# A change to a kernel

A Trainium2 kernel in Tile. Each change is traced through the code before it is run; then its result is given, and at the end why.

## The inputs

From the reference program:

~~~python
D_MODEL = 1024
BATCH = 1
SEQ = 1024
DEPTH = 2
S5_WIDTH = D_MODEL // 2
S5_GROUP = 16
S5_GROUPS = S5_WIDTH // S5_GROUP
S5_STATE = 64
DT_MIN = 0.001
DT_MAX = 0.1
HEAD_DIM = 64
N_Q_HEADS = 8
N_KV_HEADS = 2
Q_PER_KV = N_Q_HEADS // N_KV_HEADS
ATT_WIDTH = N_Q_HEADS * HEAD_DIM
KV_WIDTH = N_KV_HEADS * HEAD_DIM
WINDOW = 128
BLOCK = 128
NUM_BUCKETS = 32
MAX_DISTANCE = 128
D_FF = ((8 * D_MODEL // 3 + 255) // 256) * 256
RMS_EPS = 1e-6
NEG_INF = -1e30
IN_WIDTH = S5_WIDTH + ATT_WIDTH + 2 * KV_WIDTH + 2 * D_MODEL
kernel_name = "hybrid_s5_swa_gated_encoder"
_drawn_inputs = setup_inputs
def setup_inputs(seed: int = 0) -> dict:
    key = jax.random.key(seed)
    ks = jax.random.split(key, 24)
    f32 = jnp.float32
    nrm = lambda k, shape, s: jax.random.normal(k, shape, f32) * s
    G, P, H = S5_GROUPS, S5_STATE, S5_GROUP
    lam_im = jnp.broadcast_to(math.pi * jnp.arange(P, dtype=f32), (DEPTH, 2, G, P))
    return {
        "x": jax.random.normal(ks[0], (BATCH, SEQ, D_MODEL), f32),
        "norm1_g": 1.0 + nrm(ks[1], (DEPTH, D_MODEL), 0.02),
        "norm2_g": 1.0 + nrm(ks[2], (DEPTH, D_MODEL), 0.02),
        "final_g": 1.0 + nrm(ks[3], (D_MODEL,), 0.02),
        "w_in": nrm(ks[4], (DEPTH, D_MODEL, IN_WIDTH), D_MODEL ** -0.5),
        "s5_lambda_re": -0.5 + nrm(ks[5], (DEPTH, 2, G, P), 0.01),
        "s5_lambda_im": lam_im + nrm(ks[6], (DEPTH, 2, G, P), 0.01),
        "s5_log_dt": jax.random.uniform(ks[7], (DEPTH, 2, G), f32, math.log(DT_MIN), math.log(DT_MAX)),
        "s5_b_re": nrm(ks[8], (DEPTH, 2, G, P, H), (2 * H) ** -0.5),
        "s5_b_im": nrm(ks[9], (DEPTH, 2, G, P, H), (2 * H) ** -0.5),
        "s5_c_re": nrm(ks[10], (DEPTH, 2, G, H, P), P ** -0.5),
        "s5_c_im": nrm(ks[11], (DEPTH, 2, G, H, P), P ** -0.5),
        "s5_d": nrm(ks[12], (DEPTH, S5_WIDTH), 1.0),
        "s5_w_glu": nrm(ks[13], (DEPTH, S5_WIDTH, S5_WIDTH), S5_WIDTH ** -0.5),
        "attn_sink": nrm(ks[14], (DEPTH, N_Q_HEADS), 0.1),
        "rel_bias": nrm(ks[15], (NUM_BUCKETS, N_Q_HEADS), 0.1),
        "w_branch_a": nrm(ks[16], (DEPTH, S5_WIDTH, D_MODEL), S5_WIDTH ** -0.5),
        "w_branch_b": nrm(ks[17], (DEPTH, ATT_WIDTH, D_MODEL), ATT_WIDTH ** -0.5),
        "w_out": nrm(ks[18], (DEPTH, D_MODEL, D_MODEL), D_MODEL ** -0.5),
        "ffn_w_gate": nrm(ks[19], (DEPTH, D_MODEL, D_FF), D_MODEL ** -0.5),
        "ffn_w_up": nrm(ks[20], (DEPTH, D_MODEL, D_FF), D_MODEL ** -0.5),
        "ffn_w_down": nrm(ks[21], (DEPTH, D_FF, D_MODEL), D_FF ** -0.5),
    }
def setup_inputs(seed=0):
    import zlib
    import numpy as np
    out = dict(_drawn_inputs(seed))
    spreads = {}
    factors = {'norm1_g': 7.339,
     'norm2_g': 2.683,
     'final_g': 3.003,
     's5_lambda_re': 8.0,
     'attn_sink': 8.0,
     'rel_bias': 7.718}
    for name, (base, spread) in spreads.items():
        noise = np.random.default_rng([zlib.crc32(name.encode()), seed]).standard_normal(out[name].shape)
        drawn = base * np.exp(spread * noise) if base else spread * noise
        out[name] = __import__('jax').numpy.asarray(drawn.astype(out[name].dtype))
    for name, factor in factors.items():
        out[name] = (out[name] * factor).astype(out[name].dtype)
    return out
~~~

## The kernel

This version passes the check below. Parts that the changes do not touch are left out, as marked.

~~~python
import math
import numpy as np
import concourse.bass as bass
import concourse.tile as tile
from concourse import mybir
F32 = mybir.dt.float32
F32R = mybir.dt.float32r
I32 = mybir.dt.int32
AF = mybir.ActivationFunctionType
ALU = mybir.AluOpType
ADD, SUB, MUL = ALU.add, ALU.subtract, ALU.mult
PSUM = bass.MemoryType.PSUM
# ... lines 13 to 15 left out
DM = 1024
KT = DM // P
HC = 512
DEPTH = 2
NPAIR = 16
NFF = 22
# ... lines 22 to 27 left out
M_U, M_Q, M_K, M_V, M_GA, M_GB = 0, 4, 8, 9, 10, 18
# ... lines 29 to 40 left out
W_BUFS = 3
# ... lines 42 to 45 left out
    def __init__(self, src, n, slots=False):
        self.src, self.n, self.slots = src, n, slots
# ... lines 48 to 51 left out
        self.src = quad.src[0]
        self.hi = self.lo = None
class Quad:
    def __init__(self, src1, src2):
        self.src = (src1, src2)
        self.raw = [None, None]
        self.a, self.b, self.c, self.d, self.e = (QuadPart(self, k) for k in "abcde")
# ... lines 59 to 68 left out
class Trunk:
# ... lines 70 to 74 left out
    def A(self, name, dt=F32):
        return self.pa.tile([P, HC], dt, tag="a", name=name)
    def PS(self, name):
        return self.pp.tile([P, HC], F32, tag="p", name=name)
    def split(self, src, name):
        hi, lo = self.A(name + "h", F32R), self.A(name + "l", F32R)
        self.nc.scalar.copy(hi, src)
        self.nc.vector.tensor_tensor(lo, src, hi.bitcast(F32), SUB)
        return hi, lo
# ... lines 84 to 95 left out
    def quad_part(self, g):
        nc, V, q = self.nc, self.nc.vector, g.quad
        r1, r2 = q.raw
        lo, up = slice(0, HC), slice(HC, DM)
        if g.kind == "a":
            src = r1
        elif g.kind == "b":
            src = self.pw.tile([P, DM], F32, tag="sm", name="sm", bufs=1)
# ... lines 104 to 107 left out
        elif g.kind == "c":
            src = self.A("s3")
            V.tensor_tensor(src, r1[:, lo], r2[:, lo], SUB)
        else:
            src = r2[:, up] if g.kind == "d" else q.s4
# ... lines 113 to 118 left out
    def parts(self, g):
# ... lines 120 to 124 left out
        else:
            g.hi = self.pw.tile([P, DM], F32R, tag="whi", name="whi", bufs=W_BUFS)
            g.lo = self.pw.tile([P, DM], F32R, tag="wlo", name="wlo", bufs=W_BUFS)
        nc.scalar.copy(g.hi[:, :n], g.raw[:, :n])
        nc.vector.tensor_tensor(g.lo[:, :n], g.raw[:, :n], g.hi[:, :n].bitcast(F32), SUB)
    def chain(self, ps, g, off, xs, part=None):
# ... lines 131 to 140 left out
    def piece(self, ps, g, off, xs, start):
        from functools import partial
        mm = partial(self.nc.tensor.matmul, skip_group_check=not start)
        for k, (xh, xl) in enumerate(xs):
            s = off + k * P
            wh, wl = g.hi[:, s:s + P], g.lo[:, s:s + P]
            mm(ps, lhsT=wh, rhs=xh, start=start and k == 0, stop=False)
            mm(ps, lhsT=wh, rhs=xl, start=False, stop=False)
            mm(ps, lhsT=wl, rhs=xh, start=False, stop=k == len(xs) - 1)
# ... lines 150 to 153 left out
        for i, (_, gs) in enumerate(self.seq):
# ... lines 155 to 161 left out
        for i, (fn, gs) in enumerate(self.seq):
# ... lines 163 to 227 left out
    def bias_tile(self, head):
        b = self.A(f"bias{head}")
        src = bass.AP(tensor=self.brow.tensor, offset=self.brow.offset + head * HC, ap=[[1, P], [1, 384]])
        self.nc.sync.dma_start(b[:, 0:384], src)
        return b
    def square_acc(self, x, acc, first, eng=None):
# ... lines 234 to 251 left out
        V = Later(nc.vector)
# ... lines 253 to 255 left out
        for _ in range(3):
# ... lines 257 to 272 left out
    def normed(self, x, h, gi, name, out, keep=None):
        nc = self.nc
        ys = {}
        for m in range(KT + 1):
            if m < KT:
                ys[m] = self.A("y")
                nc.vector.scalar_tensor_tensor(ys[m], x(m), self.gains[:, gi, m:m + 1], self.r[h], MUL, MUL)
            if m:
                y = ys.pop(m - 1)
                out[m - 1] = self.split(y, name)
                if keep is not None:
# ... lines 284 to 286 left out
    def first_half(self, h):
        nc = self.nc
        xs = []
        for m in range(KT):
            x = self.A("x")
            nc.sync.dma_start(x, self.t["xt"][m, h])
            xs.append(x)
        return xs
    def first_pair(self, h, m, x):
        nc, g = self.nc, self.gains[:, 0, m:m + 1]
        hi, lo = self.A("xgh", F32R), self.A("xgl", F32R)
        nc.scalar.activation(hi, x, AF.Copy, scale=g)
        nc.vector.scalar_tensor_tensor(lo, x, g, hi.bitcast(F32), MUL, SUB)
        self.xg[h][m] = (hi, lo)
    def s5_scalars(self):
        nc = self.nc
        V = self.later = Later(nc.vector)
# ... lines 304 to 310 left out
        def tmp():
            return pool.pop()
        def exp(out, x):
# ... lines 314 to 317 left out
            V.tensor_scalar(k, k, MAGIC, None, SUB)
# ... lines 319 to 338 left out
        V.tensor_scalar(k, k, MAGIC, None, SUB)
# ... lines 340 to 353 left out
        V.tensor_scalar(r, r, MAGIC, None, SUB)
        V.tensor_tensor(k, k, r, SUB)
# ... lines 356 to 369 left out
        V.tensor_scalar(nr, ar, 1.0, None, SUB)
# ... lines 371 to 380 left out
        V.tensor_tensor(a, a, b, SUB)
        V.tensor_tensor(ci, a, den, MUL)
        self.keep = keep
        self.sp = [[[self.pd.tile([P, HC], F32, name=f"sp{l}_{q}_{k}") for k in range(3)] for q in range(NPAIR)]
                   for l in range(DEPTH)]
        self.ed = [[self.pd.tile([P, 240], F32, name=f"ed{l}_{q}") for q in range(4)] for l in range(DEPTH)]
    def cmul(self, outr, outi, xr, xi, yr, yi, t):
        V = self.nc.vector
        V.tensor_tensor(outr, xr, yr, MUL)
        V.tensor_tensor(t, xi, yi, MUL)
        V.tensor_tensor(outr, outr, t, SUB)
# ... lines 392 to 395 left out
    def steps(gen, n):
        return [(lambda: next(gen, None),) for _ in range(n)]
    def s5_layer_scalars(self, l):
        nc, V = self.nc, self.nc.vector
# ... lines 400 to 427 left out
        PB, PX, PC = self.A("PB"), self.A("PX"), self.A("PC")
        for ri, s in ((0, pr), (1, pi)):
            sv = s[:, 0:9 * D].rearrange("p (k d q) -> p d q k", d=2, q=NPAIR)
            vb, vx = (t.rearrange("p (d q j r) -> p d q j r", d=2, q=NPAIR, r=2) for t in (PB, PX))
            vc = PC.rearrange("p (r d q j) -> p r d q j", r=2, d=2, q=NPAIR)[:, ri]
            for d, b, c in ((0, sv[:, 0, :, 7::-1], sv[:, 0, :, 1:9]), (1, sv[:, 1, :, 0:8], sv[:, 1, :, 8:0:-1])):
                nc.scalar.copy(vb[:, d, :, :, ri], b)
                nc.scalar.activation(vx[:, d, :, :, 1 - ri], b, AF.Copy, scale=-1.0 if ri else 1.0)
                nc.scalar.copy(vc[:, d], c)
# ... lines 437 to 445 left out
        for tc_, ts_, kc, ks, lv in ((v(E2c), v(E2s), 5, 8, 4), (e1[:, 0], e1[:, 1], 6, 9, 2)):
            pc_, ps_ = K[:, kc, sl], K[:, ks, sl]
# ... lines 448 to 460 left out
        for c in range(2):
            nc.scalar.copy(ea[:, 0, :, c], e1[:, c])
            nc.scalar.activation(ea[:, 1, :, 1 - c], e1[:, c], AF.Copy, scale=-1.0 if c else 1.0)
        self.prep = dict(Br=Br, Bi=Bi, Cr=Cr, Ci=Ci, PB=PB, PX=PX, PC=PC, E2c=E2c, E2s=E2s, EA=EA)
    def s5_prep_items(self, l):
# ... lines 466 to 469 left out
        for q, g in enumerate(gens):
            run = self.steps(g, 4)
            out += run[0:2]
            cost += [2.1, 2.1]
            if len(pe) == PE_BEHIND:
                out.append(pe.pop(0))
                cost.append(0.3)
            out.append(run[2])
            cost.append(2.1 if l or q < TB_EARLY else 0)
            pe.append(run[3])
        return out + pe, cost + [0.3] * len(pe)
    def s5_table(self, l, q):
        nc, p = self.nc, self.prep
        S4 = [P, 2, 8, 16]
        TB, tmp = self.A("TB"), self.A("tt")
# ... lines 485 to 489 left out
        V = nc.vector
# ... lines 491 to 494 left out
        nc.scalar.copy(t[:, :, :, 64:], half)
# ... lines 496 to 498 left out
    def s5_table_early(self, l, q):
        self.nc.gpsimd.dma_start(self.sp[l][q][2], self.s5_table(l, q))
    def s5_prep_pair(self, l, q):
        nc, V, p = self.nc, self.nc.vector, self.prep
# ... lines 503 to 505 left out
        sp = self.sp[l][q]
# ... lines 507 to 520 left out
        if q % 4 == 0:
# ... lines 522 to 524 left out
            for r, src in ((0, p["Br"]), (1, p["Bi"])):
                sv = src.rearrange("p (d q h) -> p q d h", d=2, q=NPAIR)[:, q:q + 4]
                for g in range(2):
                    nc.scalar.copy(bd[64 * g:64 * g + 64, r, g], sv[64 * g:64 * g + 64])
# ... lines 529 to 539 left out
        V.tensor_tensor(o[:, :, 1], o[:, :, 1], t1, SUB)
        for g in range(2):
            dst = bass.AP(tensor=sp[1].tensor, offset=sp[1].offset + g * 256, ap=[[HC, 64], [64 * HC, 2], [1, 256]])
# ... lines 543 to 547 left out
        ps = self.PS("pswb")
# ... lines 549 to 552 left out
        nc.scalar.copy(WBT, ps)
        nc.gpsimd.dma_start(sp[0], WBT)
# ... lines 555 to 558 left out
        self.taps.append((BD.rearrange("p (q d r m) -> p q d r m", q=4, d=2, r=2)[:, i],
                          CA.rearrange("p (r d c) -> p d r c", d=2, r=2), cc))
        if i == 3:
            self.psE = self.PS("psE")
            for d, dst, win in ((1, slice(0, 112), slice(16, 128)), (0, slice(128, 240), slice(0, 112))):
                for r in range(2):
                    for k, (bd, ca, _) in enumerate(self.taps):
                        nc.tensor.matmul(self.psE[32 * k:32 * k + 32, dst], lhsT=bd[:, d, r], rhs=ca[:, d, r, win],
                                         start=r == 0, stop=r == 1)
            for n, (d, r) in enumerate(((0, 0), (0, 1), (1, 0), (1, 1))):
                for k, (bd, _, cc) in enumerate(self.taps):
                    nc.tensor.matmul(self.psE[32 * k:32 * k + 32, 112:128], lhsT=bd[:, d, r], rhs=cc[r][:, d],
                                     start=n == 0, stop=n == 3)
        if i == 3:
            es = self.A("es")
            nc.scalar.copy(es[:, 0:240], self.psE[:, 0:240])
            qq = l * 4 + q // 4
            V.scalar_tensor_tensor(es[:, 112:128], self.m16, self.s5d[:, qq:qq + 1], es[:, 112:128], MUL, ADD)
            nc.gpsimd.dma_start(self.ed[l][q // 4], es[:, 0:240])
# ... lines 578 to 585 stand in the diff
        def half(h):
            def run(part=None):
                if part != 1:
                    st[h] = self.PS(f"pj{m}")
                self.chain(st[h], g, 0, (xs or self.hn)[h], part)
                if apart is None and part != 0:
                    done(h, st[h])
            return run
        if apart is not None:
            apart.extend([(lambda: done(0, st[0]),), (lambda: done(1, st[1]),)])
# ... lines 596 to 599 left out
    def natural(self, ps, h, dst, scale=1.0, rev=False, r=None):
        pv = ps.rearrange("p (j n) -> p j n", j=4)
        for T in range(2):
            o = dst[T][:, ::-1] if rev else dst[T]
            o = o.rearrange("p (n j) -> p j n", j=8)[:, 4 * h:4 * h + 4]
            w = slice(64 * T, 64 * T + 64)
            if r is None:
# ... lines 607 to 610 left out
    def tile_kv(self, l, m, store, xs=None):
        def done(h, ps):
            if h == 0:
                store.extend([self.A("kv0"), self.A("kv1")])
            self.natural(ps, h, store, r=xs and self.r)
        return self.proj(l, m, done, xs)
    def key_tiles(self, kn, kv, T):
        kk = self.kt[kv, T] = self.A(f"kk{kv}{T}")
        for o in (slice(0, 64), slice(64, 128)):
            self.nc.scalar.copy(kk[o], kn[T][64 * kv:64 * kv + 64])
    def value_tiles(self, vn):
        nc = self.nc
        for T in range(2):
            pt = self.PS("vt")
            for b in range(4):
                nc.tensor.transpose(pt[:, b * P:(b + 1) * P], vn[T][:, b * P:(b + 1) * P], self.ident)
            self.vt.append(self.A("vt"))
            nc.scalar.copy(self.vt[T], pt)
    def tile_q(self, l, i, xs=None):
        st = {}
        def done(h, ps):
            if h == 0:
                st["qn"] = [self.A("qn0"), self.A("qn1")]
            qn = st["qn"]
            self.natural(ps, h, qn, 0.125, rev=True, r=xs and self.r)
            if h == 0:
                return
            for T in range(2):
                self.qt[i, T] = qn[T]
        return self.proj(l, M_Q + i, done, xs)
    def tile_u(self, l, i):
        nc = self.nc
        def done(h, ps):
            u = self.A("u")
            nc.scalar.copy(u, ps)
            nc.gpsimd.dma_start(self.ud[i][:, 4 * h:4 * h + 4, :], u.rearrange("p (j n) -> p j n", j=4))
        return self.proj(l, M_U + i, done)
    def tile_gate(self, l, m0, i, store):
        nc = self.nc
        def done(h, ps):
            th = self.A(f"th{h}")
            nc.scalar.activation(th, ps, AF.Tanh, scale=0.5)
            store[i, h] = self.pd.tile([P, HC], F32, name=f"g{l}_{m0}_{i}_{h}")
            nc.gpsimd.dma_start(store[i, h], th)
        return self.proj(l, m0 + i, done)
    def att_scores(self, l, kv, b):
        nc, V = self.nc, self.nc.vector
        k0, k1 = max(b - 1, 0), min(b + 2, 8)
        n = (k1 - k0) * P
# ... lines 660 to 664 left out
        spans = [(a, min(k1, (a // 4 + 1) * 4)) for a in range(k0, k1) if a == k0 or a % 4 == 0]
        for i in range(2):
            pss = [self.PS("s") for _ in range(2)]
            q = self.qt[2 * kv + i, Tq]
            for a, e in spans:
                for j, ps in enumerate(pss):
                    r = slice(64 * j, 64 * j + 64)
                    nc.tensor.matmul(ps[:, (a - k0) * P:(e - k0) * P], lhsT=q[r, (3 - oq) * P:(4 - oq) * P],
                                     rhs=self.kt[kv, a // 4][r, (a % 4) * P:(a % 4 + e - a) * P], start=a == k0, stop=e == k1)
            for j, ps in enumerate(pss):
                h = 2 * i + j
                hd = 4 * kv + h
# ... lines 677 to 679 left out
                ex.append(x)
# ... lines 681 to 683 left out
        V.tensor_tensor(es, nm, self.sink[:, l, 4 * kv:4 * kv + 4], ADD)
        nc.scalar.activation(es, es, AF.Exp)
        return ex, k0, k1, sm
    def att_scale(self, l, kv, ex, k0, k1, sm):
        nc, V = self.nc, self.nc.vector
        n = (k1 - k0) * P
# ... lines 690 to 694 left out
    def att_transpose(self, ex, k0, k1):
        nc = self.nc
        out = []
        for k in range(k1 - k0):
            ps = self.PS("pt")
            for h in range(4):
                nc.tensor.transpose(ps[:, h * P:(h + 1) * P], ex[h][:, k * P:(k + 1) * P], self.ident)
            out.append(self.A("p"))
            nc.scalar.copy(out[k], ps)
        return out
    def att_values(self, kv, b, pt, k0, k1):
        nc = self.nc
        ps = self.PS("pv")
        n = k1 - k0
        for k in range(n):
            vb = k0 + k
            v = self.vt[vb // 4][:, vb % 4 * P + 64 * kv:vb % 4 * P + 64 * kv + 64]
# ... lines 712 to 715 left out
        T, o = divmod(b, 4)
        if o == 0:
            for i in range(2):
                self.yb[2 * kv + i, T] = self.A(f"yb{kv}{i}")
        for i in range(2):
            nc.vector.tensor_copy(self.yb[2 * kv + i, T][:, (3 - o) * P:(4 - o) * P], ps[:, i * P:(i + 1) * P])
    def att_pairs(self, kv):
        nc = self.nc
        for i in range(2):
            kt = 2 * kv + i
            for h in range(2):
                hi, lo = self.A(f"ybh{kt}", F32R), self.A(f"ybl{kt}", F32R)
                for T in range(2):
                    s = self.yb[kt, T][:, ::-1].rearrange("p (n j) -> p j n", j=8)[:, 4 * h:4 * h + 4]
                    w = slice(64 * T, 64 * T + 64)
                    ho = hi.rearrange("p (j n) -> p j n", j=4)[:, :, w]
                    lw = lo.rearrange("p (j n) -> p j n", j=4)[:, :, w]
                    nc.scalar.copy(ho, s)
                    nc.vector.tensor_tensor(lw, s, ho.bitcast(F32), SUB)
                self.ybp[h][kt] = (hi, lo)
    def bias_load(self, kv):
        for h in range(4 * kv, 4 * kv + 4):
# ... lines 738 to 744 stand in the diff
            self.att_scale(l, u // 8, *stage[u])
        def transpose(u):
            ex, k0, k1, _ = stage[u]
            stage[u] = (self.att_transpose(ex, k0, k1), k0, k1)
        def values(u):
            self.att_values(u // 8, u % 8, *stage.pop(u))
        taken = 0
        for i in range(18):
            want = min(len(fill), round(per * (i + 1)) + max(0, i - 15))
            self.add(fill[taken:want])
            taken = max(taken, want)
            if i < 16:
                self.item(lambda u=i: scores(u))
            if l == 0 and 0 <= i - 1 < TB_MID - TB_EARLY:
                self.item(lambda q=TB_EARLY + i - 1: self.s5_table_early(0, q))
            if 0 <= i - 2 < 16:
                self.item(lambda u=i - 2: values(u))
            if 0 <= i - 1 < 16:
                self.item(lambda u=i - 1: transpose(u))
            if i < 16:
                self.item(lambda u=i: scale(u))
# ... lines 766 to 772 stand in the diff
        nc = self.nc
        st = {}
        for k, nm in enumerate(("wbt", "ca", "tb")):
            if l == 0 and k == 2 and q >= TB_MID:
                st[nm] = self.s5_table(l, q)
                continue
            st[nm] = self.A("s5" + nm)
            nc.sync.dma_start(st[nm], self.sp[l][q][k])
        uk = self.A("s5uk")
        m, o = divmod(q, 4)
        ut = self.ud[m]
        src = bass.AP(tensor=ut.tensor, offset=ut.offset + 32 * o * 1024, ap=[[128, P], [16 * 1024, 2], [1, P]])
        nc.sync.dma_start(uk[:, 0:256].rearrange("p (g n) -> p g n", g=2), src)
        ed = self.ed[l][m]
        for g in range(2):
            src = bass.AP(tensor=ed.tensor, offset=ed.offset + (32 * o + 16 * g) * 240 + 112,
                          ap=[[240, 16], [-16, 8], [1, 128]])
            nc.sync.dma_start(uk[:, 256 + g * P:256 + (g + 1) * P], src)
        st["uk"] = uk
        return st
    def s5_states(self, l, q, st):
        nc, V = self.nc, self.nc.vector
        ps = self.PS("s5x")
# ... lines 796 to 814 left out
        V.tensor_tensor(av[:, :, 1], av[:, :, 1], bv[:, :, 1], SUB)
# ... lines 816 to 826 left out
        V.tensor_tensor(Sv[:, :, 0], Sv[:, :, 0], bv[:, :, 0], SUB)
        V.tensor_tensor(Sv[:, :, 1], Sv[:, :, 1], bv[:, :, 1], ADD)
        SG = self.A("s5sg")
        for g in range(2):
            for r in range(2):
                nc.scalar.copy(SG[64 * r:64 * r + 64, g * 256:(g + 1) * 256].rearrange("p (d n) -> p d n", d=2),
                               Sv[64 * g:64 * g + 64, :, r])
        st["S"] = SG
    def s5_output(self, l, i, st):
        nc = self.nc
        ys = self.PS("s5y")
        for k in range(2):
# ... lines 839 to 841 left out
            for g in range(2):
                y = ys[:, (2 * g + k) * P:(2 * g + k + 1) * P]
# ... lines 844 to 848 left out
        nc.scalar.activation(t, ys, AF.Square, scale=math.sqrt(0.044715))
        for k in range(2):
            st.pop(2 * i + k)
        st["y", i] = ys, t
    def s5_gelu(self, i, st):
        nc, V = self.nc, self.nc.vector
        ys, t = st["y", i]
        w = self.A("s5w")
        V.scalar_tensor_tensor(w, t, 1.0, ys, ADD, MUL)
        nc.scalar.activation(t, w, AF.Tanh, scale=math.sqrt(2.0 / math.pi))
    def s5_store(self, i, st):
        nc = self.nc
        ys, t = st.pop(("y", i))
        m, o = divmod(2 * i, 4)
        zt = self.zd[m]
        nc.vector.scalar_tensor_tensor(t, t, 1.0, ys, ADD, MUL)
# ... lines 865 to 876 left out
    def s5_items(self, l, fill, per):
        st = self.s5_st
        fill = list(fill)
        taken = [0]
        N = NPAIR // 2
        def filler(x):
            want = max(taken[0], min(len(fill), round(per * x)))
            self.add(fill[taken[0]:want])
            taken[0] = want
        def load(q):
            st[q] = self.s5_load(l, q)
        for i in range(N + 4 - S5_LEAD):
            j, o = i + S5_LEAD - 1, i + S5_LEAD - 3
            on, out, end, more = S5_LEAD <= j < N, 0 <= o < N, 0 <= o - 1 < N, j + 1 < N
            if end:
                self.item(lambda i=o - 1: self.s5_store(i, st))
            if out:
                self.item(lambda i=o: self.s5_output(l, i, st))
            if on:
                self.item(lambda q=2 * j: self.s5_states(l, q, st[q]))
            if more:
                self.item(lambda q=2 * j + 2: load(q))
            filler(i + 0.5)
            if on:
                self.item(lambda q=2 * j + 1: self.s5_states(l, q, st[q]))
            if out:
                self.item(lambda i=o: self.s5_gelu(i, st))
            if more:
                self.item(lambda q=2 * j + 3: load(q))
            filler(i + 1)
        return fill[taken[0]:]
    def pair_weights(self, name, l, i):
        return Granule(self.t[name][l, i].rearrange("p m k c -> p (m k c)"), DM)
    def branch_items(self, l, name, xs, ths, done):
# ... lines 911 to 913 left out
        def fetch(k):
            if k < 16 and k not in ld:
                ld[k] = [self.A("thr") for _ in ths]
                for t, th in zip(ld[k], ths):
                    self.nc.sync.dma_start(t, th[order[k]])
        gs = [self.pair_weights(name, l, i) for i in range(4)]
        for k, (m, h) in enumerate(order):
            def run(k=k, m=m, h=h, g=gs[m // 2]):
                for j in range(k, k + 3):
                    fetch(j)
                ps = self.PS("br")
                self.chain(ps, g, (m % 2) * HC, xs(h))
                done(m, h, ps, *ld.pop(k))
            out.append((run, gs[m // 2]))
        return out
    def glu_items(self, l):
        nc, V = self.nc, self.nc.vector
# ... lines 931 to 938 left out
        def pairs(k):
            for h in range(2):
                zp[h][k] = self.split(z[k, h], f"zp{k}")
        def run(h, m):
            ps = self.PS("glu")
            self.chain(ps, gs[m // 2], (m % 2) * HC, zp[h])
            t = self.A("gt")
            nc.scalar.activation(t, ps, AF.Tanh, scale=0.25)
            V.scalar_tensor_tensor(t, t, 1.0, z[m, h], ADD, MUL)
            hi, lo = self.A(f"yah{m}", F32R), self.A(f"yal{m}", F32R)
            nc.scalar.activation(hi, t, AF.Copy, scale=0.25)
            V.scalar_tensor_tensor(lo, t, 0.25, hi.bitcast(F32), MUL, SUB)
            self.ya[h][m] = (hi, lo)
        for h in range(2):
            for m in range(4):
                out.append((lambda h=h, m=m: run(h, m), gs[m // 2]))
# ... lines 955 to 960 stand in the diff
        self.acc = [None, None]
        self.hn2 = [[None] * KT, [None] * KT]
        src = self.t["xt"] if l == 0 else self.hs
        pst = {}
        def run(m, h, g, part=None):
            if part != 1:
                x = self.h2[m, h] = self.A("h2")
                nc.sync.dma_start(x, src[m, h])
                pst[m, h] = self.PS("wo")
            ps, x = pst[m, h], self.h2[m, h]
            self.chain(ps, g, 0, self.mg[h], part)
            if part == 0:
                return
            V.tensor_tensor(x, x, ps, ADD)
            nc.gpsimd.dma_start(self.hs[m, h], x)
            if m == 0:
                self.acc[h] = self.A(f"sqb{h}")
            self.square_acc(x, self.acc[h], m == 0)
# ... lines 979 to 981 left out
        items = [((lambda part=None, m=m, h=h: run(m, h, gs[m], part)), gs[m]) for m, h in order]
        return items
    def norm_parts(self, h, name, gi=None, x=None, dst=None, keep=None):
        st = {}
        def apply():
            if "gen" not in st:
                dst()[h] = [None] * KT
                st["gen"] = self.normed(x, h, gi, name, dst()[h], keep)
            next(st["gen"], None)
        return [(lambda: st.__setitem__(0, self.rstd_a(self.acc[h])),),
                (lambda: self.r.__setitem__(h, self.rstd_b(st[0], f"{name}{h}")),)] + [(apply,)] * 4
    @staticmethod
    def halves(run):
        return [(lambda: run[0](0),) + run[1:], (lambda: run[0](1),) + run[1:]]
    def ffn_items(self, l, fill, head):
        nc, V = self.nc, self.nc.vector
# ... lines 998 to 1001 left out
        early = quads < 4
        ys = {} if early else None
        hx = {}
        def gate(f, h, g, st, part=None):
            if part != 1:
                st[h, "g"] = self.PS("fg")
            self.chain(st[h, "g"], g, 0, self.hn2[h], part)
# ... lines 1009 to 1011 left out
        def up(f, h, g, st, part=None):
            if part != 1:
                st[h, "u"] = self.PS("fu")
            self.chain(st[h, "u"], g, 0, self.hn2[h], part)
        def up_out(f, h, st):
# ... lines 1017 to 1019 left out
            ff[h][f] = self.split(s, f"ff{f % 6}")
        def down(gi, m, h, g):
            f0, n = groups[gi]
            if gi < last:
                ps = self.PS("dn")
                self.chain(ps, g, 0, [ff[h][f] for f in range(f0, f0 + n)])
                t = self.A("dx")
                nc.scalar.copy(t, ps)
# ... lines 1028 to 1030 left out
            for at in orders[gi][k:k + 3]:
                if at not in hx:
                    hx[at] = self.A("h2")
                    nc.sync.dma_start(hx[at], self.hs[at])
            self.h2[m, h] = hx.pop((m, h))
            ps = self.PS("dn")
            self.chain(ps, g, 0, [ff[h][f] for f in range(f0, f0 + n)])
            x = self.h2[m, h]
            V.tensor_tensor(x, x, ps, ADD)
            if m == 0:
                self.acc[h] = self.A(f"sqc{h}")
            self.square_acc(x, self.acc[h], m == 0)
            if l == 0:
                nc.gpsimd.dma_start(self.hs[m, h], x)
        n0, n1 = (self.norm_parts(h, "rf", 2 * l + 1, lambda m, h=h: self.h2[m, h], lambda: self.hn2, ys) for h in range(2))
        main = []
# ... lines 1047 to 1082 stand in the diff
            def second():
                b["u2"] = self.A("qu")
                V.tensor_tensor(b["u2"], b["p1"], b["y"], ADD)
            def gate0():
                b["s0"] = self.A("ts")
                nc.scalar.activation(b["s0"], b["x"], AF.Tanh, scale=0.5)
            def third():
                V.tensor_tensor(b["p1"], b["p1"], b["y"], ADD)
                b["c22"] = self.A("qc")
                V.tensor_tensor(b["c22"], b["p1"], b["v"], ADD)
            def half0():
                s = b["s0"]
                V.scalar_tensor_tensor(s, s, 1.0, b["x"], ADD, MUL)
                V.tensor_tensor(b["p1"], b["p1"], b["w"], ADD)
                V.scalar_tensor_tensor(s, b["p1"], 0.5, s, MUL, MUL)
                ff[0][f] = self.split(s, "ffa")
            def gate1():
                V.tensor_tensor(b["u2"], b["u2"], b["v"], ADD)
                b["s1"] = self.A("ts")
                nc.scalar.activation(b["s1"], b["u2"], AF.Tanh, scale=0.5)
            def half1():
                s = b["s1"]
                V.scalar_tensor_tensor(s, s, 1.0, b["u2"], ADD, MUL)
                V.scalar_tensor_tensor(s, b["c22"], 0.5, s, MUL, MUL)
                ff[1][f] = self.split(s, "ffb")
            return p, [(fn,) for fn in (first, second, gate0, third, half0, gate1, half1)]
        for f in range(min(NFF, quads)):
            gg = Granule(self.t["w_gate"][l, f].rearrange("p k c -> p (k c)"), DM)
            gu = Granule(self.t["w_up"][l, f].rearrange("p k c -> p (k c)"), DM)
# ... lines 1112 to 1116 left out
            blocks.append((G, go, U, uo))
        made = {f: quad_items(f) for f in range(quads, NFF)}
        orders = {}
        for gi, (f0, n) in enumerate(groups):
            for f in range(f0, f0 + n):
                if f in made:
                    p, e = made[f]
# ... lines 1124 to 1126 left out
                    if f + 1 < f0 + n:
                        main += [made[f + 1][0][0]]
# ... lines 1129 to 1131 left out
                if f == 0:
                    G1, go1, U1, uo1 = blocks[1]
                    a, b, c = (self.halves(x) for x in head[-3:])
                    g, u = self.halves(G[0]), self.halves(U[0])
                    main += head[:-3] + [a[0], n0[0], a[1], b[0], n0[1], n0[2], b[1], n0[3], c[0], n0[4], n0[5], c[1],
                                         g[0], n1[0], g[1], go[0], u[0], n1[1], n1[2], u[1], n1[3], n1[4], G1[0], n1[5],
# ... lines 1138 to 1142 left out
            if gi == last:
                def start_next():
                    self.acc = [None, None]
                main.append((start_next,))
# ... lines 1147 to 1151 left out
            if f0 + n == quads:
                if early:
                    extra = [(lambda j=j: sums(j),) for j in range(4)] + \
                            [(lambda j=j, k=k: sum_pairs(j, k),) for k in (1, 0, 2, 3) for j in range(4)]
                else:
                    extra = [it for j in range(4) for it in
                             [(lambda j=j: sums(j),)] + [(lambda j=j, k=k: sum_pairs(j, k),) for k in (1, 0, 2, 3)]]
                w = 4 if early else 12
# ... lines 1160 to 1163 left out
        if fill:
            a = len(head) + 12
            b = fill_end
            main = main[:a] + self.mix(main[a:b], *fill) + main[b:]
        return main
    def build(self):
        nc, V = self.nc, self.nc.vector
        self.hs = self.pd.tile([KT, 2, P, HC], F32, name="hs")
        self.hn = [[None] * KT, [None] * KT]
        self.acc, self.r = [None, None], [None, None]
        xs = {}
        self.xg = [[None] * KT, [None] * KT]
        self.gains = self.pc.tile([P, 5, KT], F32, name="gains")
        def square(h, m):
            if m == 0:
                self.acc[h] = self.A(f"sqa{h}")
            self.square_acc(xs[h][m], self.acc[h], m == 0)
        def start():
# ... lines 1182 to 1184 left out
            xs[0] = self.first_half(0)
            self.fetch_to(2)
            xs[1] = self.first_half(1)
# ... lines 1188 to 1190 left out
            for h in range(2):
                self.ahead(h + 1)
                for m in range(KT):
                    self.first_pair(h, m, xs[h][m])
        self.item(start)
        tail = []
        for l in range(DEPTH):
# ... lines 1198 to 1205 left out
            kn, vn = [], []
            first = None if l else self.xg
            kc, ke = self.two(self.tile_kv, l, M_K, kn, first)
            vc, ve = self.two(self.tile_kv, l, M_V, vn, first)
            qc, qe = self.two(self.tile_q, l, 0, first)
            q1 = self.tile_q(l, 1, first)
            keys = [(lambda kn=kn, kv=kv, T=T: self.key_tiles(kn, kv, T),) for kv in range(2) for T in range(2)]
            vals = (lambda vn=vn: self.value_tiles(vn),)
            bias0 = (lambda: self.bias_load(0),)
            pairs = [(lambda: self.att_pairs(0),), (lambda: self.att_pairs(1),)]
            us = [it for i in range(4) for it in self.tile_u(l, i)]
            q23 = self.tile_q(l, 2) + self.tile_q(l, 3)
# ... lines 1218 to 1224 stand in the diff
            for k, (ld, sts) in enumerate(zip(loads, states)):
                a = 18 - 2 * S5_LEAD + k
                tail_items.setdefault(a - 2, []).append(ld)
                tail_items.setdefault(a, []).append(sts)
            if l == 0:
                nsink = (lambda: V.tensor_scalar(self.nsink, self.sink, -1.0, None, MUL),)
                scal = [(lambda: self.later.issue(10),)] * 3 + [(lambda: self.later.issue(len(self.later.calls)),)]
                def squares(h):
                    for m in range(KT):
# ... lines 1234 to 1236 left out
                self.add([(start_layer,), kc[0], vc[0], sq[0], kc[1], n0[0], sq[1], vc[1], n0[1], ke[0], ve[0], n1[0], n0[2],
                          qc[0], n1[1], n0[3], ke[1], ve[1], qe[0], n0[4], qc[1], n0[5], n1[2], qe[1], q1[0], n1[3], scal[0],
                          n1[4], scal[1], q1[1], n1[5], scal[2], nsink])
                self.strict = range(len(self.seq))
                prep, cost = self.s5_prep_items(0)
                mixed = self.mix(us + gb, scal[3:] + prep, [1] + cost)
                b0, b1 = self.steps(self.bias_rows(), 2)
                mixed = mixed[:14] + [b0] + mixed[14:20] + [b1] + mixed[20:]
                self.add(mixed[:-12] + keys[:2] + mixed[-12:-6] + [vals] + mixed[-6:-2] + [bias0] + mixed[-2:])
# ... lines 1246 to 1257 stand in the diff
            def done_a(m, h, ps, t, b):
                V.scalar_tensor_tensor(b, b, 1.0, self.mb.pop((m, h)), ADD, MUL)
                V.scalar_tensor_tensor(t, t, 1.0, ps, ADD, MUL)
                V.tensor_tensor(t, t, b, ADD)
                hi, lo = self.A(f"mgh{m}", F32R), self.A(f"mgl{m}", F32R)
                nc.scalar.activation(hi, t, AF.Copy, scale=0.5)
                V.scalar_tensor_tensor(lo, t, 0.5, hi.bitcast(F32), MUL, SUB)
                self.mg[h][m] = (hi, lo)
            bb = self.branch_items(l, "w_br_b", lambda h: self.ybp[h], (), done_b)
            ba = self.branch_items(l, "w_br_a", lambda h: self.ya[h], (ta, tb), done_a)
            early, split, glu = self.glu_items(l)
# ... lines 1269 to 1275 stand in the diff
            left = left[n:]
            if l == 0:
                rest = left + ba
            else:
                rest = left + [it for p in zip(bb, ba) for it in p]
            self.add(rest)
            ffn = self.ffn_items(l, self.s5_prep_items(1) if l == 0 else None, self.w_out_items(l))
            if l == 0:
                tail = ffn[-16:]
                self.add(ffn[:-16])
            else:
                self.add(ffn[:-8])
                ends = [self.norm_parts(0, "rz"), self.norm_parts(1, "rz")]
                self.add(ffn[-8:-6] + [ends[0][0]] + ffn[-6:-5] + [ends[0][1]] + ffn[-5:-4] + [(lambda: self.finish(0),)] +
                         ffn[-4:] + list(ends[1][:2]) + [(lambda: self.finish(1),)])
    def two(self, make, *args):
        self.apart = []
        c = make(*args)
        e = self.apart
        self.apart = None
        return c, e
    @staticmethod
    def mix(a, b, costs=None):
        costs = costs or [1] * len(b)
        total, out, t, done = sum(costs), [], 0, 0
        for i, it in enumerate(a):
            out.append(it)
            while t < len(b) and done + costs[t] / 2 <= total * (i + 1) / len(a):
                done += costs[t]
                out.append(b[t])
# ... lines 1306 to 1309 left out
        nc, V = self.nc, self.nc.vector
# ... lines 1311 to 1314 left out
def trunk(tc, t):
    from contextlib import ExitStack
    with ExitStack() as s:
        pc = s.enter_context(tc.tile_pool(name="pc", bufs=1))
        pm = s.enter_context(tc.tile_pool(name="pm", bufs=1))
        pw = s.enter_context(tc.tile_pool(name="pw", bufs=1))
        pa = s.enter_context(tc.tile_pool(name="pa", bufs=N_SLOTS))
        pp = s.enter_context(tc.tile_pool(name="pp", bufs=8, space=PSUM))
        pd = s.enter_context(tc.tile_pool(name="pd", bufs=1, space=DRAM))
# ... lines 1324 to 1331 left out
def _constants():
# ... lines 1333 to 1335 left out
    onehot = np.zeros((32, HC), np.float32)
    mask = np.full((8, HC), NEG, np.float32)
    for i in range(HC):
# ... lines 1339 to 1343 left out
def _layout(a):
# ... lines 1345 to 1355 left out
    x = f["x"].reshape(P, 8, DM).transpose(2, 1, 0).reshape(KT, P, 2, HC).transpose(0, 2, 1, 3)
# ... lines 1357 to 1360 left out
    s5b = np.stack([pair(f[k]).reshape(DEPTH, P, HC) for k in ("s5_b_re", "s5_b_im")], axis=1)
    s5c = np.stack([pair(f[k].transpose(0, 1, 2, 4, 3)).reshape(DEPTH, P, HC) for k in ("s5_c_re", "s5_c_im")], axis=1)
    out = {
        "xt": x,
        "gains": gains.reshape(5, KT, P).transpose(2, 0, 1),
        "w_in": cols(f["w_in"], KT, 26),
# ... lines 1367 to 1370 left out
        "w_gate": cols(f["ffn_w_gate"], KT, NFF),
        "w_up": cols(f["ffn_w_up"], KT, NFF),
        "w_down": cols(f["ffn_w_down"], NFF, KT),
        "s5p": s5p, "s5b": s5b, "s5c": s5c,
        "s5d": f["s5_d"].reshape(DEPTH * 4, P).T,
# ... lines 1376 to 1380 left out
def kernel(**inputs):
# ... lines 1382 to 1388 left out
    t["out"] = nc.dram_tensor("out", (KT, 2, P, HC), F32, kind="ExternalOutput").ap()
# ... lines 1390 to 1395 left out
~~~

## The check

Each version is built for the chip and then run in the instruction-level simulator with its race detector on. The run must end, and the outputs must be finite and agree with the reference within bounds. A version can fail by a data race, a semaphore race, a deadlock, NaN or inf, wrong values, a read of memory that it has not written, or a refusal by the build. The simulator fills memory that was never written with NaN and refuses most reads of bytes that still belong to an earlier tile. Tile gives a tile its slot at its first write; tiles of one tag take their slots in the order in which the code first writes them, while other ready work may be reordered; a deadlock over slots is found when the kernel is built. The race detector takes semaphore waits and drains, with what follows from them, as order. Queue order serves between TensorE's matmuls and transposes, except in the row-tile case below; on another engine it does not order a compute instruction's write after an earlier compute instruction's read, whatever the distance. It also counts as data races, when nothing orders them, two engines on one PSUM bank and 32-partition quadrant, reads included; two matmuls from different row tiles of one tiling mode into one bank and quadrant; and two Pool instructions in which different Q7 cores both read or both write the same 16 partitions, the cores being counted from each operand's start partition. A wait on an engine's compute instruction covers its earlier compute instructions. Most reads of SBUF or PSUM bytes last written under another tensor's name are refused, padding included.

## Change 1, to the kernel above

~~~diff
--- before.py
+++ after.py
@@ -578,8 +578,11 @@
         yield
     def w_in(self, l, m):
         return Granule(self.t["w_in"][l, m].rearrange("p k c -> p (k c)"), DM)
-    apart = None
+    apart = grab = None
     def proj(self, l, m, done, xs=None):
+        if self.grab is not None:
+            self.grab.append((m, done))
+            return []
         g = self.w_in(l, m)
         apart = self.apart
         st = {}
@@ -738,7 +741,7 @@
             self.bias[h] = self.bias_tile(h)
     def attention_items(self, l, keys, q23, fill, per, tail):
         stage = {}
-        fill = (list(fill[:2]) if l else []) + q23 + list(fill[2 if l else 0:])
+        fill = q23 + list(fill)
         def scores(u):
             stage[u] = self.att_scores(l, u // 8, u % 8)
         def scale(u):
@@ -766,7 +769,7 @@
             if i == 6:
                 self.item(lambda: self.bias_load(1))
             self.add(tail.get(i, []))
-            if i in (5, 7):
+            if i in (5, 7) and keys[-1]:
                 self.add([keys[(i - 1) // 2]])
         return fill[taken:]
     def s5_load(self, l, q):
@@ -955,6 +958,75 @@
         early = [(lambda k=k: prep(k),) for k in range(4)]
         split = [(lambda k=k: pairs(k),) for k in range(4)]
         return early, split, out
+    def sums(self, T, ys, pairs, j):
+        V = self.nc.vector
+        at = ((j, 0), (j, 1), (j + 4, 0), (j + 4, 1))
+        if ys is not None:
+            y11, y12, y21, y22 = (ys.pop(a) for a in at)
+        else:
+            y11, y12, y21, y22 = (self.A("y") for _ in at)
+            for y, (m, h) in zip((y11, y12, y21, y22), at):
+                hi, lo = pairs[h][m]
+                V.tensor_tensor(y, hi.bitcast(F32), lo.bitcast(F32), ADD)
+        V.tensor_tensor(y11, y12, y11, SUB)
+        V.tensor_tensor(y12, y22, y12, SUB)
+        V.tensor_tensor(y22, y22, y11, SUB)
+        V.tensor_tensor(y21, y21, y22, SUB)
+        for k, y in enumerate((y11, y22, y12, y21)):
+            T[k][j] = (y, None)
+    def sum_pairs(self, T, j, k):
+        T[k][j] = self.split(T[k][j][0], f"tt{k}")
+    def quad_products(self, src1, src2, pairs, T):
+        q = Quad(*(s.rearrange("p k c -> p (k c)") for s in (src1, src2)))
+        b = {}
+        def product(bank, g, off, xs, start):
+            def run():
+                if start:
+                    b[bank] = self.PS(f"q{bank}")
+                self.piece(b[bank], g, off, xs(), start)
+            return (run, g)
+        B = lambda h, a: lambda: pairs()[h][a:a + 4]
+        return [product("x", q.a, 0, B(0, 0), True), product("y", q.b, HC, lambda: T[1], True),
+                product("v", q.b, 0, lambda: T[0], True), product("x", q.a, HC, B(0, 4), False),
+                product("y", q.c, 0, lambda: T[2], False), product("w", q.d, 0, lambda: T[3], True),
+                product("v", q.e, 0, B(1, 4), False)], b
+    def linear_quads(self, l, made, T):
+        nc, V = self.nc, self.nc.vector
+        self.grab = tiles = []
+        for f in made:
+            f()
+        self.grab = None
+        out, nxt = [], []
+        for (m1, done1), (m2, done2) in zip(tiles[::2], tiles[1::2]):
+            p, b = self.quad_products(self.t["w_in"][l, m1], self.t["w_in"][l, m2], lambda: self.hn, T)
+            def first(b=b):
+                b["p1"] = self.A("qp")
+                nc.scalar.copy(b["p1"], b["x"])
+            def second(b=b):
+                b["u2"] = self.A("qu")
+                V.tensor_tensor(b["u2"], b["p1"], b["y"], ADD)
+            def out11(b=b, done=done1):
+                done(0, b["x"])
+            def sum22(b=b):
+                V.tensor_tensor(b["p1"], b["p1"], b["y"], ADD)
+                b["c22"] = self.A("qc")
+                V.tensor_tensor(b["c22"], b["p1"], b["v"], ADD)
+            def out2(b=b, done=done2):
+                V.tensor_tensor(b["p1"], b["p1"], b["w"], ADD)
+                done(0, b["p1"])
+                done(1, b["c22"])
+            def out12(b=b, done=done1):
+                V.tensor_tensor(b["u2"], b["u2"], b["v"], ADD)
+                done(1, b["u2"])
+            nxt.append((p, [(fn,) for fn in (first, second, out11, sum22, out2, out12)]))
+        for k, (p, e) in enumerate(nxt):
+            if k == 0:
+                out.append(p[0])
+            out += [p[1], e[0], p[2], e[1], p[3], p[4], e[2], p[5], e[3]]
+            if k + 1 < len(nxt):
+                out.append(nxt[k + 1][0][0])
+            out += [e[4], p[6], e[5]]
+        return out
     def w_out_items(self, l):
         nc, V = self.nc, self.nc.vector
         self.h2 = {}
@@ -1047,36 +1119,11 @@
         blocks = []
         T = [[None] * 4 for _ in range(4)]
         def sums(j):
-            at = ((j, 0), (j, 1), (j + 4, 0), (j + 4, 1))
-            if early:
-                y11, y12, y21, y22 = (ys.pop(a) for a in at)
-            else:
-                y11, y12, y21, y22 = (self.A("y") for _ in at)
-                for y, (m, h) in zip((y11, y12, y21, y22), at):
-                    hi, lo = self.hn2[h][m]
-                    V.tensor_tensor(y, hi.bitcast(F32), lo.bitcast(F32), ADD)
-            V.tensor_tensor(y11, y12, y11, SUB)
-            V.tensor_tensor(y12, y22, y12, SUB)
-            V.tensor_tensor(y22, y22, y11, SUB)
-            V.tensor_tensor(y21, y21, y22, SUB)
-            for k, y in enumerate((y11, y22, y12, y21)):
-                T[k][j] = (y, None)
+            self.sums(T, ys, self.hn2, j)
         def sum_pairs(j, k):
-            T[k][j] = self.split(T[k][j][0], f"tt{k}")
+            self.sum_pairs(T, j, k)
         def quad_items(f):
-            q = Quad(self.t["w_gate"][l, f].rearrange("p k c -> p (k c)"), self.t["w_up"][l, f].rearrange("p k c -> p (k c)"))
-            b = {}
-            def product(bank, g, off, xs, start):
-                def run():
-                    if start:
-                        b[bank] = self.PS(f"q{bank}")
-                    self.piece(b[bank], g, off, xs(), start)
-                return (run, g)
-            B = lambda h, a: lambda: self.hn2[h][a:a + 4]
-            p = [product("x", q.a, 0, B(0, 0), True), product("y", q.b, HC, lambda: T[1], True),
-                 product("v", q.b, 0, lambda: T[0], True), product("x", q.a, HC, B(0, 4), False),
-                 product("y", q.c, 0, lambda: T[2], False), product("w", q.d, 0, lambda: T[3], True),
-                 product("v", q.e, 0, B(1, 4), False)]
+            p, b = self.quad_products(self.t["w_gate"][l, f], self.t["w_up"][l, f], lambda: self.hn2, T)
             def first():
                 b["p1"] = self.A("qp")
                 nc.scalar.copy(b["p1"], b["x"])
@@ -1218,7 +1265,9 @@
             gb = [it for i in range(8) for it in self.tile_gate(l, M_GB, i, tb)]
             ga = [it for i in range(8) for it in self.tile_gate(l, M_GA, i, ta)]
             src = (lambda m, h: xs[h][m]) if l == 0 else (lambda m, h: self.h2[m, h])
-            n0, n1 = (self.norm_parts(h, "ra", 2 * l, lambda m, h=h, src=src: src(m, h), lambda: self.hn) for h in range(2))
+            ys, T = {}, [[None] * 4 for _ in range(4)]
+            n0, n1 = (self.norm_parts(h, "ra", 2 * l, lambda m, h=h, src=src: src(m, h), lambda: self.hn, ys if l else None)
+                      for h in range(2))
             v1, v2 = self.halves(vc[0])
             loads, states = self.s5_head(l)
             tail_items = {11: pairs[:1] if l == 0 else []}
@@ -1246,12 +1295,20 @@
                 left = self.attention_items(l, keys, q23, ga, 0.6, tail_items)
                 self.add(pairs[1:])
             else:
-                k1, k2 = self.halves(kc[0])
+                s = [(lambda j=j, T=T, ys=ys: self.sums(T, ys, self.hn, j),) for j in range(4)]
+                sp = [[(lambda j=j, k=k, T=T: self.sum_pairs(T, j, k),) for j in range(4)] for k in range(4)]
+                kn, vn = [], []
+                keys = [(lambda kn=kn, kv=kv, t=t: self.key_tiles(kn, kv, t),) for kv in range(2) for t in range(2)]
+                vals = (lambda vn=vn: self.value_tiles(vn),)
+                us = self.linear_quads(l, [lambda i=i: self.tile_u(l, i) for i in range(4)], T)
+                kvq = self.linear_quads(l, [lambda: self.tile_kv(l, M_K, kn), lambda: self.tile_kv(l, M_V, vn),
+                                            lambda: self.tile_q(l, 0), lambda: self.tile_q(l, 1)], T)
+                a, c = (self.halves(x) for x in (gb[0], gb[2]))
                 self.add(tail[:-6] + [n0[0]] + tail[-6:-4] + [n0[1], n0[2], tail[-4], n0[3], tail[-3], n0[4], tail[-2], n0[5],
                                                               tail[-1], (start_layer,)] +
-                         [k1, n1[0], k2, v1, n1[1], n1[2], v2, n1[3], n1[4], n1[5], qc[0], ke[0], ve[0], qe[0], kc[1], ke[1],
-                          vc[1], ve[1]] + keys[:2] + [qc[1], qe[1], vals, bias0] + q1 + us[:2])
-                left = self.attention_items(l, keys, q23, us[2:] + gb + ga, 1, tail_items)
+                         [a[0], n1[0], a[1], c[0], n1[1], n1[2], c[1], n1[3], n1[4], n1[5], gb[4], *s[:2], gb[1], *s[2:], *sp[1],
+                          gb[3], *sp[0], gb[5], *sp[2], *sp[3]] + us + kvq[:13] + keys + [vals] + kvq[13:] + [bias0])
+                left = self.attention_items(l, [None] * 4, q23, gb[6:] + ga, 0.9, tail_items)
             def done_b(m, h, ps):
                 self.mb[m, h] = self.A("mb")
                 nc.scalar.copy(self.mb[m, h], ps)
@@ -1269,7 +1326,7 @@
             if l == 0:
                 left = self.s5_items(l, left + bb, 2.2)
             else:
-                left = self.s5_items(l, left, 2)
+                left = self.s5_items(l, left, 1)
             n = min(4, len(left))
             self.add(early[:3] + split[:3] + left[:n // 2] + early[3:] + (pairs[:1] if l else []) + left[n // 2:n] + split[3:] +
                      (self.mix(glu, pairs[1:]) if l else glu))
~~~

### Trace

1. Hunks in order.
- `proj`: a new attribute `grab`. While it is a list, `proj` records `(m, done)` and returns `[]`.
- `attention_items`: `fill = q23 + list(fill)` for both layers. The key insertion at `i in (5, 7)` now also needs `keys[-1]`.
- New methods `sums`, `sum_pairs`, `quad_products` and `linear_quads`. They use tag "a" tiles `y`, `tt`, `qp`, `qu`, `qc`, and PSUM tiles `qx`, `qy`, `qv`, `qw`.
- `ffn_items`: `sums`, `sum_pairs` and `quad_items` now call those methods.
- Layer setup: `ys, T` are created and `norm_parts` receives `ys if l else None`.
- Layer 1 sequence: new `kn`, `vn`, `keys`, `vals`, `us`, `kvq`; the attention call receives `[None] * 4`, fill `gb[6:] + ga`, rate 0.9.
- `s5_items` rate in layer 1 goes from 2 to 1.

2. `grab`. Does a captured tile still get a right `done`? `self.grab = tiles = []` is set, each `f()` runs `tile_u`, `tile_kv` or `tile_q`, whose `proj` call appends `(m, done)`, and then `self.grab = None`. The earlier calls (`kc`, `vc`, `qc`, `q1`, `q23`, `gb`, `ga`) were built with `grab` None. `apart` is also None after `two`. For `kvq`, `tiles` is (8, K), (9, V), (4, Q0), (5, Q1), so `zip(tiles[::2], tiles[1::2])` gives (K,V) and (Q0,Q1). For `us` it gives (0,1) and (2,3). The capture is sound.

3. FFN refactor. `quad_products(self.t["w_gate"][l, f], self.t["w_up"][l, f], lambda: self.hn2, T)` performs the same rearrange on each source, and its products are those of the removed lines. `self.sums(T, ys, self.hn2, j)` branches on `ys is not None`; the old branch was `early`, and `ys = {} if early else None` makes the two equal. Nothing changes there.

4. Algebra of one linear pair. Is each bank read at the right moment of its accumulation? The emitted order is p0, p1, e0, p2, e1, p3, p4, e2, p5, e3, (next p0), e4, p6, e5.
- e0 copies `x` after p0 and before p3, which adds the second half of K: right.
- e1 forms `u2 = p1 + y` after p1 and before p4: right.
- e2 reads `x` after p3, giving the first tile's half 0.
- e3 adds the full `y` after p4 to `p1`, then `c22 = p1 + v` before p6 extends `v`: right.
- e4 adds `w` after p5 for the second tile's half 0 and hands over `c22` for half 1.
- e5 adds the full `v` after p6 and calls `done(1, b["u2"])` for the first tile's half 1.
This is the assignment that the FFN makes with `gate0`, `third`, `half0`, `gate1` and `half1`. Four banks, plus the next pair's `x`, stay below the 8 buffers. Each accumulation group has its own PSUM tile, so one group's first matmul does not clear another group's bits; the Trainium skill's PSUM page makes the zero region a whole bank on the written quadrants.

5. `T` before use. `sums` runs for j = 0..3 and `sp[1]`, `sp[0]`, `sp[2]`, `sp[3]` all stand before `us`. `sums` pops `ys[(j,0)]`, `ys[(j,1)]`, `ys[(j+4,0)]` and `ys[(j+4,1)]`. Those entries come from `keep` in `normed`, whose writing lines are left out. Both norms end at `n0[5]` and `n1[5]` before `*s[:2]`. Order is kept as far as the printed lines show.

6. Gates. `gb` has two items per tile, 16 in all. Items 0 and 2 are halved into `a` and `c`, items 4, 1, 3 and 5 are placed whole, and `gb[6:]` goes to the filler. Each is used once. `store[i, h]` is allocated per call, so the changed order does no harm.

7. The split of `kvq`. Which items does `kvq[:13]` contain? Counting for k = 0:
- index 0: p0
- index 1: p1; 2: e0; 3: p2; 4: e1; 5: p3; 6: p4; 7: e2; 8: p5; 9: e3
- index 10: the Q pair's p0, since `k + 1 < len(nxt)`
- index 11: e4; 12: p6; 13: e5
The first pair therefore ends at index 13, after 14 items with the Q pair's p0 among them. `kvq[:13]` ends with p6, and e5 is the first item of `kvq[13:]`. The sequence is `kvq[:13] + keys + [vals] + kvq[13:]`, so all four `key_tiles` and `value_tiles` precede K's `out12`.

8. Does anything the keys read depend on e5? For pair (K,V), `done1` belongs to K. At e2, `done(0, b["x"])` extends `kn` with `kv0` and `kv1` and calls `natural` with h = 0. That writes `o.rearrange("p (n j) -> p j n", j=8)[:, 4 * h:4 * h + 4]`: columns with column mod 8 in 0..3, in both T tiles, 256 of 512 columns each. Columns with mod 8 in 4..7 are written only by `done(1, b["u2"])` in e5.

9. The reader: `nc.scalar.copy(self.kt[kv, T][o])` in effect, printed as `nc.scalar.copy(kk[o], kn[T][64 * kv:64 * kv + 64])`, takes all 512 columns of `kn[T]`. For the first trip, kv=0, T=0, it reads partitions 0–63, columns 0..511, of which 4..7, 12..15 and so on have no writer yet. The middle trip (kv=0, T=1) and the last (kv=1, T=1) are the same on their partitions. Could Tile move e5 ahead of the copy? Its dependencies follow traced order: a later write waits for an earlier read, so `out12` is ordered after the copies. `kn` was rebound to a fresh list, so no earlier K tile supplies those bytes. The slot of `kv0` is a tag "a" slot that earlier tiles used, so the unwritten columns hold an earlier tile's bytes or NaN.

10. Could the item runner reorder? Its lines 153 to 161 and the loop after 161 are partly left out; the printed loop takes `self.seq` in order. `value_tiles` reads `vn`, filled by `done2(0)` and `done2(1)` in e4 at index 11, so V is complete. Only K is short by half.

11. Remaining places. `attention_items` with `[None] * 4` skips the key insertion; layer 0 still passes real keys, so `keys[2]` and `keys[3]` go in at i = 5 and 7. In layer 1 `q23` is four items at rate 0.9, all taken by i = 3, before unit 8 needs `qt[2..3]`. Q0 and Q1 finish in `kvq[13:]` before attention. Slot counts depend on `N_SLOTS`, whose line is left out, so no total can be formed.

12. Weighing. The cut at 13 puts the key copies one item too early on every schedule, and they read half of each K tile before its write. A slot deadlock is possible but nothing printed shows one. The forecast is a refused read of columns of `kv0` that have not been written under that tile; NaN further on would only be its consequence.

Verdict before the run: it reads memory that it has not written, or goes out of bounds (chance of passing: 4 in 100).

### Result

The version read memory that it had not written, or went out of bounds.

~~~text
RuntimeError: Attempt to read data for sbuf tensor kv0_13200 (id: 2081) accessed memory that's potentially conflicting with
  - wls_12955 (line 76, 
~~~

## Trying a fix

Steps 7 to 9 found this fault: `kv0_13200` is K's T=0 tile, read by `key_tiles` while its other columns still belong to `wls_12955`, likely the slot's earlier owner; the message is cut after line 76. The cut must include index 13, K's `out12`, before `keys`.

~~~diff
--- before.py
+++ after.py
@@ -1308,5 +1308,5 @@
                                                               tail[-1], (start_layer,)] +
                          [a[0], n1[0], a[1], c[0], n1[1], n1[2], c[1], n1[3], n1[4], n1[5], gb[4], *s[:2], gb[1], *s[2:], *sp[1],
-                          gb[3], *sp[0], gb[5], *sp[2], *sp[3]] + us + kvq[:13] + keys + [vals] + kvq[13:] + [bias0])
+                          gb[3], *sp[0], gb[5], *sp[2], *sp[3]] + us + kvq[:14] + keys + [vals] + kvq[14:] + [bias0])
                 left = self.attention_items(l, [None] * 4, q23, gb[6:] + ga, 0.9, tail_items)
             def done_b(m, h, ps):
~~~

Both halves of K and V are now written before `keys` and `vals`, and the Q pair still finishes before attention. The products and their weights keep their order. K's `u2` and bank `v` are finished with before the key copies ask for slots, so the patch itself adds no pressure. The remaining risk is a slot deadlock or a second fault in layer 1 that this read hid, since `N_SLOTS` and the writer of `ys` are left out. Chance of passing: 85 in 100.

The patched version passed the check.

The run confirms that the cut at 14 removes the unwritten read and that no slot deadlock follows in the build; the patched version was not run on a chip. It cures the fault and adds no more order than needed: `out12` stands directly before `keys`. The earlier owner of the slot was a guess, marked likely. The printed lines show no second place to mend.

## Why change 1 failed

By the check, bytes have to be written under a tile's own name before most reads of them, this copy included; Tile orders a later write after the traced copy and cannot supply it earlier. In the kernel before the change, `ke[1]` stood before `keys[:2]`, so both halves of K were written first. By the code a chip is harmed too: the copies take stale key columns, and the later write does not reach them (not run).

The trace in hindsight. The forecast before the run was right. Steps 7 to 9 decided it, and they hold, as do the 14 items up to the end of the first pair, the 256 columns and the four `q23` items taken by i = 3.

Steps 5, 10 and 11 rested in part on left-out lines: the `keep` writes in `normed`, the item runner, and `N_SLOTS`. The message settles step 9's alternative for the refused read: it met bytes that still belonged to another tile. The possible slot deadlock is answered by the patched version for itself, since it built. Its pass also bears out, in the simulator only, the algebra of step 4.

To carry over. When a list of emitted work is cut at a fixed index to slip in a consumer, count the items by hand and confirm that every write of bytes that the consumer reads, here both halves of the tile, lies before the cut.
